# A change to a kernel

A Trainium2 kernel in raw Bass. Each change is traced through the code before it is run; then its result is given, and at the end why.

## The inputs

From the reference program:

~~~python
D_MODEL = 1024
BATCH = 1
SEQ = 512
DEPTH = 2
N_EVEN = (DEPTH + 1) // 2
N_ODD = DEPTH // 2
NORM_EPS = 1e-6
SSD_HEAD_DIM = 64
SSD_HEADS = 16
SSD_GROUPS = 2
SSD_HEADS_PER_GROUP = SSD_HEADS // SSD_GROUPS
SSD_STATE = 128
SSD_CHUNK = 128
CONV_WIDTH = 4
D_SSM = SSD_HEADS * SSD_HEAD_DIM
CONV_DIM = D_SSM + 2 * SSD_GROUPS * SSD_STATE
GLA_HEADS = 4
GLA_KEY_DIM = D_MODEL // 2
GLA_VAL_DIM = D_MODEL
GLA_HEAD_K = GLA_KEY_DIM // GLA_HEADS
GLA_HEAD_V = GLA_VAL_DIM // GLA_HEADS
GLA_GATE_RANK = 16
GLA_GATE_NORM = 16.0
GLA_CHUNK = 64
IN_SIZES = (D_SSM, CONV_DIM, SSD_HEADS, GLA_KEY_DIM, GLA_KEY_DIM, GLA_VAL_DIM, GLA_VAL_DIM, GLA_GATE_RANK)
IN_COLS = sum(IN_SIZES)
MIX_WIDTH = D_SSM + GLA_VAL_DIM
MLA_HEADS = 16
MLA_NOPE = 64
MLA_ROPE = 32
MLA_V = 64
MLA_Q_RANK = 384
MLA_KV_RANK = 256
ROPE_THETA = 10000.0
ATTN_BLOCK = 128
FFN_HIDDEN = -(-(8 * D_MODEL) // (3 * 256)) * 256
CHUNK = 64
N_MIXERS = 2
RET_HEADS = 4
RET_QK_DIM = 256
RET_V_DIM = 512
EPS = 1e-6
def setup_inputs(seed=0):
    out = dict(first_inputs(seed))
    for name, value in second_inputs(seed + 1).items():
        if name != "x":
            out[name + "_2"] = value
    return out
def setup_inputs(seed=0):
    import zlib
    import numpy as np
    out = dict(_drawn_inputs(seed))
    spreads = {}
    factors = {'ssd_norm': 3.488,
     'gla_norm': 5.521,
     'mix_norm_odd': 8.0,
     'q_lora_norm': 8.0,
     'kv_lora_norm': 8.0,
     'q_nope_norm': 8.0,
     'q_rope_norm': 8.0,
     'k_nope_norm': 8.0,
     'k_rope_norm': 8.0,
     'mix_norm_2': 3.027,
     'ffn_norm_2': 4.25,
     'ret_out_norm_2': 6.954,
     'sb_q_norm_2': 108.08,
     'sb_k_norm_2': 105.608}
    for name, (base, spread) in spreads.items():
        noise = np.random.default_rng([zlib.crc32(name.encode()), seed]).standard_normal(out[name].shape)
        drawn = base * np.exp(spread * noise) if base else spread * noise
        out[name] = jnp.asarray(drawn.astype(out[name].dtype))
    for name, factor in factors.items():
        out[name] = (out[name] * factor).astype(out[name].dtype)
    return out
~~~

## The kernel

This version passes the check below. Parts that the changes do not touch are left out, as marked.

~~~python
import itertools
from contextlib import ExitStack
import concourse.bass as bass
from concourse import mybir
ALU = mybir.AluOpType
ACT = mybir.ActivationFunctionType
F32 = mybir.dt.float32
F32R = mybir.dt.float32r
I32 = mybir.dt.int32
AX_X = mybir.AxisListType.X
P = 128
T = 512
TB = T // P
D = 1024
KD = D // P
EPS = 1e-6
CHUNK = 2048
HID = 2816
HALF = HID // P // 2
# ... lines 20 to 27 left out
LAYERS = ("ssd", "gla", "ffn0", "mla", "ffn1", "ret", "ffn2", "sb", "ffn3")
def constants():
    import numpy as np
    f = np.float32
    r = np.arange(P)
    c = {}
    c["ident"] = np.eye(P, dtype=f)
# ... lines 35 to 42 stand in the diff
    b = np.zeros((P, 96), f)
    b[:64, :64] = 1.0 / 64
    b[64:96, 64:96] = 1.0 / 32
    c["blk96"] = b
    rot = np.zeros((P, 96), f)
# ... lines 48 to 51 left out
    general = c
    t = np.arange(T)
    ssd = {"reset128": np.repeat((t % 128 != 0).astype(f)[None], P, 0)}
    gla = {"reset64": np.repeat((t % 64 != 0).astype(f)[None], P, 0)}
    pos = np.arange(T, dtype=f)
    inv = (f(1.0) / (f(10000.0) ** (np.arange(0, 32, 2, dtype=f) / f(32)))).astype(f)
    ang = (pos[None, :] * inv[:, None]).astype(f)
    cos = np.ones((P, T), f)
# ... lines 60 to 62 left out
    mla = {"mla_cos": cos, "mla_sin": sin}
    inv = (f(1.0) / (f(10000.0) ** (np.arange(0, 128, dtype=f) / f(128)))).astype(f)
    ang = (pos[None, :] * inv[:, None]).astype(f)
    ret = {"ret_cos": np.cos(ang).astype(f), "ret_sin": np.sin(ang).astype(f)}
    lg = np.log(1.0 - 2.0 ** (-5.0 - np.arange(RET_HEADS)))
# ... lines 68 to 74 stand in the diff
        at[name] = (n, a.shape[1])
        n += a.shape[1]
    return at, n
def block(w, rows, cols):
    a = w[rows, cols]
# ... lines 80 to 83 left out
    return np.concatenate(parts, axis=1)
def weight_chunks(i, layers):
    import numpy as np
    out = []
    def add(a):
# ... lines 89 to 213 left out
def build_program(nc, x_in, weights, general_in, param_in, phase_in, out, general_at, param_at, phase_at, layers):
# ... lines 215 to 219 left out
    with ExitStack() as stack:
        def sb(name, shape, dt=F32):
            return stack.enter_context(nc.sbuf_tensor(name, shape, dt))
        def sem(name):
            return stack.enter_context(nc.semaphore(name))
        x = sb("x", [P, KD, T])
        h_hi = sb("h_hi", [P, KD, T], F32R)
        h_lo = sb("h_lo", [P, KD, T], F32R)
        a_hi = sb("a_hi", [P, HALF, T], F32R)
        a_lo = sb("a_lo", [P, HALF, T], F32R)
        raw = sb("raw", [P, 2, CHUNK])
# ... lines 231 to 236 left out
        ps = stack.enter_context(nc.psum_tensor("ps", [P, 8, T], F32))
        def const(name):
            at, n = general_at[name]
            return gen[:, at:at + n]
        def param(name, k=0, n=1):
            at, _ = param_at[name]
            return par[:, bass.ds(at + k, n)]
        used = [0]
        def take(n, **shape):
            at = used[0]
            used[0] += n
            assert used[0] <= scratch_len, (used[0], scratch_len)
            v = scr[:, at:at + n]
            if shape:
                names = " ".join(shape)
                v = v.rearrange(f"p ({names} rest) -> p {names} rest", **shape)
            return v
        ident, ones = const("ident"), const("ones")
        s_gen = sem("constants_loaded")
        s_phase = sem("phase_constants_loaded")
# ... lines 257 to 260 left out
        s_split = sem("chunk_split")
        s_used = sem("chunk_used")
# ... lines 263 to 269 left out
        s_res = sem("x_tile_updated")
        s_gate = sem("ffn_gate_scaled")
        s_silu = sem("ffn_silu_ready")
        s_ffn = sem("ffn_hidden_ready")
# ... lines 274 to 285 left out
        phase_order = [name for name in layers if name in phase_at]
# ... lines 287 to 307 left out
        def weight(slot, kb, ncols, k, c0, n, base=0):
            s = slice(base + k * ncols + c0, base + k * ncols + c0 + n)
            return w_hi[:, slot, s], w_lo[:, slot, s]
        def features(pe, out_ap, slot, ncols, c0, n, kb=KD, base=0, hi=h_hi, lo=h_lo, k0=0,
                     ready=None):
            return product(pe, out_ap, [(*weight(slot, kb, ncols, k, c0, n, base), hi[:, k0 + k, :], lo[:, k0 + k, :])
                                        for k in range(kb)], ready)
        def features2(pe, banks, slot, ready, hi=h_hi, lo=h_lo):
            for k in range(KD):
                pe.wait_ge(*ready[k])
                for half, bank in enumerate(banks):
                    wh, wl = weight(slot, KD, 256, k, half * P, P)
                    for i, (a, b) in enumerate(((wh, hi[:, k, :]), (wh, lo[:, k, :]), (wl, hi[:, k, :]))):
                        mm = pe.matmul(ps[:, bank, :], a, b, start=(k == 0 and i == 0), stop=(k == KD - 1 and i == 2))
            return mm
        def tokens(pe, out_ap, slot, ncols, c0, n, tb):
            s = slice(tb * P, (tb + 1) * P)
            terms = []
            for k in range(KD):
                wh, wl = weight(slot, KD, ncols, k, c0, n)
                terms.append((h_hi[:, k, s], h_lo[:, k, s], wh, wl))
            return product(pe, out_ap, terms)
        used[0] = 0
        norm_rstd = take(T)
        norm_tmp = take(4 * T, b=4)
        base_norm = used[0]
        norm_sq = scr[:, scratch_len - 8 * T:scratch_len].rearrange("p (k t) -> p k t", k=8)
        used[0] = 0
# ... lines 336 to 340 left out
        used[0] = base_norm
# ... lines 342 to 344 left out
        def phase_const(stage, name):
            at, n = phase_at[stage][name]
            return phase_buf[:, at:at + n]
        used[0] = 0
# ... lines 349 to 351 left out
        used[0] = base_norm + 512
# ... lines 353 to 381 left out
        s_conv, s_convo = sem("ssd_conv_summed"), sem("ssd_conv_out")
        s_bt, s_btok, s_cb, s_cbm = sem("ssd_b_turned"), sem("ssd_b_tokens"), sem("ssd_cb"), sem("ssd_cb_masked")
        s_bcur = sem("ssd_group_b")
        s_z = sem("ssd_z_silu")
# ... lines 386 to 388 left out
        s_y4, s_ysq, s_ysum, s_yr = sem("ssd_y_gated"), sem("ssd_y_square"), sem("ssd_y_mean"), sem("ssd_y_rstd")
        s_gcopy = sem("ssd_cur_released")
        used[0] = 0
# ... lines 392 to 397 left out
        used[0] = keep_gk
# ... lines 399 to 417 left out
        used[0] = base_norm + 1024
# ... lines 419 to 422 left out
        used[0] = base_norm + 1024
# ... lines 424 to 434 left out
        used[0] = 0
# ... lines 436 to 445 left out
        s_ms, s_mx, s_mp, s_mT, s_mpt = (sem("mla_scores"), sem("mla_max"), sem("mla_exp"),
# ... lines 447 to 449 left out
        used[0] = 0
# ... lines 451 to 454 left out
        used[0] = base_norm + 3072
# ... lines 456 to 459 left out
        RW = [T - kb * P for kb in range(TB)]
        RO = [sum(RW[:kb]) for kb in range(TB)]
# ... lines 462 to 464 left out
        s_rs, s_rp = sem("ret_scores"), sem("ret_scores_decayed")
        s_ro, s_rsq, s_rsum, s_rr, s_rdone = (sem("ret_o"), sem("ret_square"), sem("ret_square_summed"),
                                            sem("ret_rstd"), sem("ret_head_done"))
        r_oo = [r_q[:, 0, :], r_q[:, 1, :], r_k[:, 0, :], r_k[:, 1, :]]
# ... lines 469 to 492 stand in the diff
        def _(sp):
            sp.dma_start(x[:, :, :], x_in).then_inc(s_x, 16)
            for at, n_pairs, pair in chunk_runs(layers):
                with sp.Fori(at, at + n_pairs) as i:
                    for slot, width in enumerate(pair):
                        sp.wait_ge(s_split, 2 * i + slot + 1)
                        sp.dma_start(raw[:, slot, 0:width],
                                     weights[bass.ds(2 * i + slot, 1), :, 0:width].rearrange("a p n -> p (a n)"))\
                          .then_inc(s_raw[slot], 16)
            sp.wait_ge(s_res, 8 * n_res + 2)
# ... lines 503 to 507 left out
        def _(pool):
            pool.sem_inc(s_split, 2)
            for at, n_pairs, pair in chunk_runs(layers):
                with pool.Fori(at, at + n_pairs) as i:
                    for slot, width in enumerate(pair):
                        pool.wait_ge(s_raw[slot], 16 * i + 16)
                        pool.wait_ge(s_used, 2 * i + slot + 1)
                        pool.sem_inc(s_begun, 1)
                        for piece in pieces(width):
                            ins = pool.tensor_copy(w_hi[:, slot, piece], raw[:, slot, piece])
                        ins.then_inc(s_hi, 1)
                        pool.wait_ge(s_hi, 2 * i + slot + 1)
                        for piece in pieces(width):
                            ins = pool.tensor_tensor(w_lo[:, slot, piece], raw[:, slot, piece],
                                                     w_hi[:, slot, piece].bitcast(F32), ALU.subtract)
                        ins.then_inc(s_split, 1)
        @block.tensor
        def _(pe):
            pe.sem_inc(s_used, 2)
# ... lines 527 to 534 left out
            def chunk_split(c):
                pe.wait_ge(s_split, c + 3)
            def h_ready(name):
                return {k: (s_h, 8 * norm_of[name] + k + 1) for k in range(KD)}
            def ffn(name):
                n = ffn_before[name]
                for half in range(2):
                    c0 = first_chunk[name] + 19 * half
                    u0 = HALF * (n + half)
                    def hidden(m, b, slot, ready=None):
                        chunk_split(c0 + m)
                        pe.wait_ge(s_ffn, u0 + m + 1)
                        if ready:
                            features2(pe, (b, 2 + b), slot, ready).then_inc(s_used, 1)
                            return
                        features(pe, ps[:, b, :], slot, 256, 0, P)
                        features(pe, ps[:, 2 + b, :], slot, 256, P, P).then_inc(s_used, 1)
# ... lines 552 to 557 left out
                    pe.wait_ge(s_ffn, u0 + HALF + 1)
# ... lines 559 to 573 left out
            def ssd(c0):
# ... lines 575 to 626 left out
                def mix(u, j):
                    ahead = j < 3
# ... lines 629 to 671 left out
                def proj_qk(hd):
                    chunk_split(c0 + 3 * hd)
                    pe.wait_ge(s_gqk, hd + 1)
                    features(pe, ps[:, 0, :], slot(hd, 0), 256, 0, P)
                    features(pe, ps[:, 1, :], slot(hd, 0), 256, P, P).then_inc(s_used, 1)
                def proj_v(hd, tb):
                    if tb == 0:
                        chunk_split(c0 + 3 * hd + 1)
                        pe.wait_ge(s_gv, hd + 1)
                    return tokens(pe, ps[:, 2 + tb // 2, (tb % 2) * 256:(tb % 2) * 256 + 256], slot(hd, 1), 256, 0, 256, tb)
# ... lines 682 to 743 left out
            def mla(c0):
# ... lines 745 to 753 left out
                for k in range(5):
                    bank = 6 if k < 3 else 7
# ... lines 756 to 759 left out
                def proj_q(u, j, e, ready=None):
                    if e == 0:
                        chunk_split(c0 + 3 + u)
                    features(pe, ps[b96, e, :], (c0 + 3 + j) % 2, 192, 96 * e, 96, kb=3,
                             ready=ready)
# ... lines 765 to 767 left out
                def proj_k(j):
                    product(pe, ps[:, 2, :], [(*kv_weights(j, k, 0), h_hi[:, 3 + k, :], h_lo[:, 3 + k, :])
                                              for k in range(2)])
                def proj_v(u, j):
                    pe.wait_ge(s_mv, u + 1)
                    for tb in range(TB):
                        s = slice(tb * P, (tb + 1) * P)
                        mm = product(pe, ps[:, 3, s], [(h_hi[:, 3 + k, s], h_lo[:, 3 + k, s], *kv_weights(j, k, P))
                                                       for k in range(2)])
                    mm.then_inc(s_used, 1)
                def means(u):
                    pe.wait_ge(s_mev, u + 1)
                    for e in range(2):
                        pe.matmul(ps[b96, e, :], const("blk96")[b96, :], m_sq[b96, e, :], start=True, stop=True)
                    pe.matmul(ps[:, 2, :], const("blk64"), m_sq[:, 2, :], start=True, stop=True).then_inc(s_mm, 1)
# ... lines 783 to 787 left out
                def scores(u, s):
                    e, qb = divmod(s, TB)
                    pe.wait_ge(s_mp, 8 * u + s + 1)
                    pe.matmul(ps[:, 4 + s % 2, 0:(qb + 1) * P], m_q[b96, e, qb * P:(qb + 1) * P],
                              m_k[b96, e, 0:(qb + 1) * P], start=True, stop=True).then_inc(s_ms, 1)
# ... lines 793 to 799 left out
                def weighted(u, e):
                    pe.wait_ge(s_mpt, 8 * u + 4 * e + 5)
                    if e == 0:
                        pe.wait_ge(s_mv, u + 2)
                        pe.wait_ge(s_mod, u + 1)
                    r = slice(64 * e, 64 * e + 64)
                    for qb in range(TB):
                        s = slice(qb * P, (qb + 1) * P)
                        for kb in range(qb + 1):
                            mm = pe.matmul(ps[:, 7, qb * P + 64 * e:qb * P + 64 * e + 64], m_pt[:, kb, s], m_v[:, kb, r],
                                           start=(kb == 0), stop=(kb == qb), skip_group_check=True)
                    mm.then_inc(s_mo, 1)
# ... lines 812 to 845 left out
                pe.matmul(ps[b96, 4, :], const("rot96")[b96, :], m_kx[b96, :], start=True, stop=True).then_inc(s_mkrot, 1)
# ... lines 847 to 856 left out
            def ret(c0, half):
                pe.wait_ge(s_res, 8 * (res_before["ret"] + half) + 2)
                def head(j):
# ... lines 860 to 864 left out
                    features2(pe, (0, 1), slot[0], h_ready("ret")).then_inc(s_used, 1)
# ... lines 866 to 868 left out
                    features(pe, ps[:, 3, :], slot[1], 256, P, P).then_inc(s_used, 1)
                    pe.wait_ge(s_rp, 4 * hd + 1)
                    pe.wait_ge(s_rsq, 4 * hd + 1)
                    for r in range(2):
# ... lines 873 to 876 left out
                        mm.then_inc(s_used, 1)
                    for r in range(2):
# ... lines 879 to 881 left out
                        features(pe, ps[:, 2 * r + 1, :], slot[4 + r], 256, P, P).then_inc(s_used, 1)
                    pe.wait_ge(s_rv, 2 * hd + 2)
                    for kb in range(TB):
                        if kb > 1:
                            pe.wait_ge(s_rp, 4 * hd + kb)
# ... lines 887 to 890 left out
                    def mean(v):
                        pe.wait_ge(s_rsq, 4 * hd + v + 2)
                        pe.matmul(ps[:, 3, :], ones, r_sq, start=(v == 0), stop=(v == 3)).then_inc(s_rsum, 1)
                    pe.wait_ge(s_rp, 4 * hd + 5)
                    pe.wait_ge(s_rg, 2 * hd + 3)
                    for v in range(4):
                        if v > 1:
                            pe.wait_ge(s_rsq, 4 * hd + v)
                        for kb in range(TB):
                            mm = pe.matmul(ps[:, 6 + v % 2, kb * P:T], r_v[:, kb, v * P:(v + 1) * P],
                                           r_p[:, RO[kb]:RO[kb] + RW[kb]], start=(kb == 0), stop=(kb == TB - 1),
                                           skip_group_check=True)
                        mm.then_inc(s_ro, 1)
                        if v:
                            mean(v - 1)
                    mean(3)
# ... lines 907 to 977 stand in the diff
            for name in layers:
                if has_norm(name) and not late_rstd(name):
                    norm(norm_of[name])
                if name.startswith("ffn"):
                    ffn(name)
                elif name == "ret":
                    for half in range(2):
                        c0 = first_chunk[name] + 16 * half
                        ret(c0, half)
                        residual(c0 + 12, res_before[name] + half, mix_before[name] + 8 * (half + 1))
                else:
                    {"ssd": ssd, "gla": gla, "mla": mla, "sb": stick}[name](first_chunk[name])
# ... lines 990 to 993 left out
        def _(act):
# ... lines 995 to 999 left out
            def settled():
                act.drain()
                return act
# ... lines 1003 to 1007 left out
            def load_phase(name):
                act.wait_ge(s_res, 8 * res_before[name] + 2)
                act.dma_start(phase_buf[:, 0:phase_len[name]], phase_in[name]).then_inc(s_phase, 16)
            def norm(name):
                n = norm_of[name]
                act.preload_act_table_set(LN_EXP)
                for k in range(KD):
                    act.wait_ge(s_res, 8 * (res_before[name] - 1) + k + 3 if res_before[name] else 2)
                    act.activation(norm_sq[:, k, :], x[:, k, :], ACT.Square).then_inc(s_sq, 1)
                    if late_rstd(name):
                        act.activation(h_hi[:, k, :], x[:, k, :], ACT.Copy, scale=param(gain_of[name], k)).then_inc(s_hh, 1)
# ... lines 1019 to 1024 left out
                for k in range(KD):
                    act.wait_ge(s_hn, 8 * early.index(name) + k + 1)
                    act.activation(h_hi[:, k, :], norm_tmp[:, k % 4, :], ACT.Copy).then_inc(s_hh, 1)
# ... lines 1028 to 1037 left out
            def wait_used(c):
                act.wait_ge(s_used, c + 3)
            def ssd(c0):
# ... lines 1041 to 1046 left out
                settled().activation(d_t2[0:16, :], d_t2[0:16, :], ACT.Ln, bias=1.0).then_inc(s_dt2, 1)
# ... lines 1048 to 1079 left out
            def gla(c0):
# ... lines 1081 to 1114 left out
            def mla(c0):
# ... lines 1116 to 1138 left out
                def rstds_exp():
                    settled().activation(m_r[0:96, 0:2, :], m_r[0:96, 0:2, :], ACT.Exp, scale=-0.5)
                    act.activation(m_r[:, 2, :], m_r[:, 2, :], ACT.Exp, scale=-0.5).then_inc(s_mr, 1)
                def v_copied(u):
                    act.wait_ge(s_mo, 2 * u + 1)
                    act.activation(m_v.rearrange("p t n -> p (t n)"), ps[:, 3, :], ACT.Copy).then_inc(s_mv, 1)
                def exps(u, s):
                    b, n = s % 2, (s % TB + 1) * P
                    act.wait_ge(s_mx, 8 * u + s + 1)
                    act.wait_ge(s_mT, 8 * u + s + 1)
                    act.activation(m_p[:, b, 0:n], ps[:, 4 + b, 0:n], ACT.Exp,
                                   bias=m_nb[:, b:b + 1], accum_out=m_rs[:, s // TB, s % TB:s % TB + 1]).then_inc(s_mp, 1)
                def copies(u, s):
# ... lines 1152 to 1154 left out
                    act.wait_ge(s_mT, 8 * u + s + 3)
# ... lines 1156 to 1182 left out
            def ret(c0, half):
                def head(j):
                    hd = 2 * half + j
                    c = c0 + 6 * j
                    for r in range(2):
                        act.drain()
                        wait_used(c + 2 + r)
                        act.activation(r_v[:, :, 256 * r:256 * r + 256],
                                       ps[:, 4 + 2 * r:6 + 2 * r, :].rearrange("p b (t n) -> p (b t) n", t=2),
                                       ACT.Copy).then_inc(s_rv, 1)
# ... lines 1193 to 1196 left out
                    for v in range(4):
                        act.wait_ge(s_ro, 4 * hd + v + 1)
                        act.wait_ge(s_rsum, 4 * hd + v + 1)
                        act.activation(r_sq, ps[:, 6 + v % 2, :], ACT.Square)
                        act.activation(r_oo[v], ps[:, 6 + v % 2, :], ACT.Copy).then_inc(s_rsq, 1)
                    act.drain()
                    act.wait_ge(s_rsum, 4 * hd + 5)
                    rstd(r_rstd, ps[:, 3, :], 1.0 / T).then_inc(s_rr, 1)
                with act.Fori(0, 2) as j:
# ... lines 1206 to 1249 stand in the diff
            for name in layers:
                if has_norm(name):
                    norm(name)
                else:
# ... lines 1254 to 1256 left out
                elif name == "ret":
                    for half in range(2):
                        ret(first_chunk[name] + 16 * half, half)
                else:
# ... lines 1261 to 1273 stand in the diff
            def wait_used(c):
                dve.wait_ge(s_used, c + 3)
            def settled():
                dve.drain()
                return dve
            def tile_of(buf, k):
                return buf[:, bass.ds(k, 1), :].rearrange("p a t -> p (a t)")
            def split(hi, lo, src):
# ... lines 1282 to 1284 left out
                return dve.tensor_tensor(lo, src, hi.bitcast(F32), ALU.subtract)
            def squares_added(n, k):
                dve.wait_ge(s_sq, 8 * n + k + 1)
                ins = settled().tensor_tensor(norm_sq[:, 0, :], norm_sq[:, 0, :], norm_sq[:, k, :], ALU.add)
                if k == KD - 3:
                    ins.then_inc(s_acc, 1)
            def gained_lo(name, k):
                dve.wait_ge(s_hh, 8 * norm_of[name] + k + 1)
                settled().scalar_tensor_tensor(h_lo[:, k, :], x[:, k, :], param(gain_of[name], k), h_hi[:, k, :].bitcast(F32),
                                               ALU.mult, ALU.subtract).then_inc(s_h, 1)
# ... lines 1295 to 1319 left out
            def ffn(name):
                for half in range(2):
                    c0 = first_chunk[name] + 19 * half
                    u0 = HALF * (ffn_before[name] + half)
                    def hidden(m, b):
# ... lines 1325 to 1333 left out
                        split(hi, lo, ffn_a).then_inc(s_ffn, 1)
# ... lines 1335 to 1356 left out
            def conv(bank, tile, n, slot):
# ... lines 1358 to 1361 left out
                for s in range(1, 4):
                    ins = settled().scalar_tensor_tensor(acc[:, s:], ps[:, bank, 0:T - s], w[3 - s], acc[:, s:],
                                                         ALU.mult, ALU.add)
                ins.then_inc(s_conv, 1)
            def ssd(c0):
# ... lines 1367 to 1371 left out
                settled().tensor_tensor_scan(d_cum[r, :], phase_const("ssd", "reset128")[r, :], d_t1[r, :], 0.0,
                                             ALU.mult, ALU.add).then_inc(s_cum, 1)
# ... lines 1374 to 1397 left out
                def segments(k):
                    dve.wait_ge(s_bc, k + 1)
                    for tb in range(TB):
                        s = slice(tb * P, (tb + 1) * P)
                        ins = dve.tensor_scalar(head_e[:, s], ps[:, 6, s], d_tok[:, 1, tb, bass.ds(k, 1)], 0.0,
# ... lines 1403 to 1413 left out
                def pair(g, u, j):
# ... lines 1415 to 1426 left out
                    for tb in range(1, TB - 1):
                        dve.drain()
                        for e in range(2):
                            s = slice(64 * e, 64 * e + 64)
                            ins = dve.scalar_tensor_tensor(prev[:, tb, s], prev[:, tb - 1, s],
# ... lines 1432 to 1462 left out
            def gla(c0):
# ... lines 1464 to 1473 left out
                    ins = dve.tensor_tensor_scan(g_cum[:, hh, :], phase_const("gla", "reset64"),
                                                 g_x[:, hh * T:(hh + 1) * T], 0.0, ALU.mult, ALU.add)
# ... lines 1476 to 1488 left out
                def mix(hd):
# ... lines 1490 to 1494 left out
                    for q in range(4):
                        dve.drain()
                        dve.wait_ge(s_gkv, 4 * hd + q + 1)
                        for c in range(2 * q, min(2 * q + 2, 7)):
# ... lines 1499 to 1501 left out
                            if c == 0:
                                ins = dve.tensor_copy(g_state[:, 1, :], kv)
                            else:
                                ins = dve.scalar_tensor_tensor(g_state[:, c + 1, :], g_state[:, c, :],
# ... lines 1506 to 1524 left out
            def mla(c0):
# ... lines 1526 to 1542 left out
                for e in range(2):
                    ins = dve.tensor_tensor(m_k[64:96, e, :], m_kx[64:96, :], m_csq[64:96, 3, :], ALU.add)
                ins.then_inc(s_mkdone, 1)
                def q_normed(u):
                    dve.drain()
                    dve.wait_ge(s_mr, u + 1)
                    for e in range(2):
                        ins = dve.scalar_tensor_tensor(m_raw[b96, e, :], m_raw[b96, e, :], m_qgain[b96, :],
# ... lines 1551 to 1571 left out
                def pair_scaled(u):
                    dve.drain()
                    dve.wait_ge(s_mp, 8 * u + 10)
# ... lines 1575 to 1581 left out
                def pair_out(u):
                    dve.drain()
                    dve.wait_ge(s_moT, u + 1)
                    dve.tensor_copy(m_of, ps[:, 7, :])
                    split(tile_of(a_hi, u), tile_of(a_lo, u), m_of).then_inc(s_mix, 1)
                    dve.drain().then_inc(s_mod, 1)
# ... lines 1588 to 1606 left out
            def ret(c0, half):
                if half == 0:
                    dve.wait_ge(s_phase, 16 * (phase_order.index("ret") + 1))
                cos, sin = phase_const("ret", "ret_cos"), phase_const("ret", "ret_sin")
                decay_at = phase_at["ret"]["decay0"][0]
                def head(j):
                    hd = 2 * half + j
                    c = c0 + 6 * j
                    for r, dst in enumerate((r_q, r_k)):
# ... lines 1616 to 1623 left out
                        dve.tensor_tensor(dst[:, 1, :], dst[:, 1, :], r_t[:, 1, :], ALU.add).then_inc(s_rq, 1)
                    for kb in range(TB):
                        dve.wait_ge(s_rs, 4 * hd + kb + 1)
                        dve.tensor_tensor(r_p[:, RO[kb]:RO[kb] + RW[kb]], ps[:, 4 + kb % 2, 0:RW[kb]],
                                          phase_buf[:, bass.ds(decay_at + T * hd, RW[kb])], ALU.mult).then_inc(s_rp, 1)
                    dve.wait_ge(s_rr, hd + 2)
                    dve.wait_ge(s_rg, 2 * hd + 3)
                    for v in range(4):
                        if v:
                            dve.drain()
                        dve.scalar_tensor_tensor(r_oo[v], r_oo[v], param("ret_norm", 4 * hd + v), r_rstd,
                                                 ALU.mult, ALU.mult)
                        settled().tensor_tensor(r_oo[v], r_oo[v], r_g[:, v, :], ALU.mult)
                        split(tile_of(a_hi, 4 * j + v), tile_of(a_lo, 4 * j + v), r_oo[v]).then_inc(s_mix, 1)
                    dve.drain().then_inc(s_rdone, 1)
                with dve.Fori(0, 2) as j:
# ... lines 1640 to 1680 stand in the diff
                    pair(i + 1, True, True)
                pair(7, True, False)
                pair_out(7)
            for name in layers:
# ... lines 1685 to 1688 left out
                elif name == "ret":
                    for half in range(2):
                        ret(first_chunk[name] + 16 * half, half)
                        residual(first_chunk[name] + 16 * half + 12, norm_after(name) if half else None)
                else:
                    {"ssd": ssd, "gla": gla, "mla": mla, "sb": stick}[name](first_chunk[name])
                    residual(first_chunk[name] + STAGE_CHUNKS[name] - 4, norm_after(name))
def kernel(**inputs):
    import numpy as np
    import concourse.bacc as bacc
# ... lines 1699 to 1705 stand in the diff
    param_at, _ = columns(params)
    phase_at = {k: columns(v)[0] for k, v in phases.items()}
    arrays = {
        "x_in": i["x"][0].reshape(T, KD, P).transpose(2, 1, 0),
        "weights": weight_chunks(i, LAYERS),
        "general": np.concatenate(list(general.values()), axis=1),
        "params": np.concatenate(list(params.values()), axis=1),
    }
    for k, v in phases.items():
# ... lines 1715 to 1717 left out
    ap = {k: nc.dram_tensor(k, a.shape, mybir.dt.from_np(a.dtype), kind="ExternalInput").ap() for k, a in arrays.items()}
# ... lines 1719 to 1723 left out
~~~

## The check

Each version is built for the chip and then run in the instruction-level simulator with its race detector on. The run must end, and the outputs must be finite and agree with the reference within bounds. A version can fail by a data race, a semaphore race, a deadlock, NaN or inf, wrong values, a read of memory that it has not written, or a refusal by the build. The simulator fills memory that was never written with NaN and refuses most reads of bytes that still belong to an earlier tile.

## Change 1, to the kernel above

~~~diff
--- before.py
+++ after.py
@@ -35,8 +35,6 @@
     c["ones"] = np.ones((P, P), f)
     c["blk64"] = (r[:, None] // 64 == r[None, :] // 64).astype(f)
     c["tri"] = (r[:, None] <= r[None, :]).astype(f)
-    c["strict"] = (r[:, None] < r[None, :]).astype(f)
-    c["later"] = (r[:, None] > r[None, :]).astype(f)
     c["lastrow"] = np.repeat((r == P - 1).astype(f)[:, None], P, 1)
     c["causal"] = np.where(r[None, :] <= r[:, None], 0.0, -1e38).astype(f)
     c["chunk64"] = ((r[:, None] <= r[None, :]) & (r[:, None] // 64 == r[None, :] // 64)).astype(f)
@@ -68,7 +66,9 @@
     i, j = t[None, :], r[:, None]
     for h in range(RET_HEADS):
         ret[f"decay{h}"] = np.where(i // 64 < j // 64, 0.0, np.exp(lg[h] * np.abs(i - j)) / 16.0).astype(f)
-    return general, ssd, gla, mla, ret
+    stick = {"sb_ident": np.eye(P, dtype=f), "sb_mask": np.where(r[:, None] < r[None, :], 0.0, -1e30).astype(f),
+             "sb_ones": np.full((P, P), -1.0, f), "sb_later": -(r[:, None] >= r[None, :]).astype(f)}
+    return general, ssd, gla, mla, ret, stick
 def columns(parts):
     at, n = {}, 0
     for name, a in parts.items():
@@ -469,24 +469,25 @@
         SBO = [0, 512, 1024, 896]
         SBW = [T - kb * P for kb in range(TB)]
         SBN = 1280
-        used[0] = base_norm
+        used[0] = base_norm + 512
         k_sq = take(2 * T, k=2)
         k_r = take(2 * T, k=2)
         k_q = take(T)
         k_k = take(T)
         k_vt = take(T)
         k_v = take(T)
-        k_l = take(SBN)
-        k_sp = take(SBN)
-        k_ls = take(SBN)
-        k_w = take(SBN)
+        k_l = take(2 * SBN, e=2)
         k_o = take(T)
         k_gain = take(1)
-        k_ps = ps[:, 3:6, :].rearrange("p b n -> p (b n)")
-        s_kev, s_kmean, s_kr, s_kqn = sem("sb_squares"), sem("sb_means"), sem("sb_rstd"), sem("sb_qk_normed")
-        s_kvt, s_kv = sem("sb_v_turned"), sem("sb_v_tokens")
-        s_kz, s_kl, s_ksp, s_klt, s_kt, s_kw, s_kwm = (sem("sb_z"), sem("sb_log"), sem("sb_softplus"), sem("sb_later"),
-                                                       sem("sb_log_weight"), sem("sb_exp"), sem("sb_weight"))
+        k_z = [ps[:, 3 * e:3 * e + 3, :].rearrange("p b n -> p (b n)") for e in range(2)]
+        k_hi, k_lo = [a[:, 8:11, :].rearrange("p k n -> p (k n)") for a in (a_hi, a_lo)]
+        k_ident, k_mask = k_hi[:, SBN:SBN + P], k_hi[:, SBN + P:SBN + 2 * P]
+        k_ones, k_later = k_lo[:, SBN:SBN + P], k_lo[:, SBN + P:SBN + 2 * P]
+        s_kpq, s_ksq, s_kraw, s_kmean = sem("sb_q_product"), sem("sb_squares"), sem("sb_qk_copied"), sem("sb_means")
+        s_kln, s_kr, s_kqn = sem("sb_q_mean_read"), sem("sb_rstd"), sem("sb_qk_normed")
+        s_kvc, s_kvt, s_kv = sem("sb_v_copied"), sem("sb_v_turned"), sem("sb_v_tokens")
+        s_kz, s_kl, s_ksp, s_klt, s_kw = (sem("sb_z"), sem("sb_log"), sem("sb_softplus_split"), sem("sb_log_weight"),
+                                          sem("sb_weight"))
         s_ko, s_kod = sem("sb_o"), sem("sb_pair_done")
         block = stack.enter_context(nc.Block())
         @block.sync
@@ -907,71 +908,91 @@
                 with pe.Fori(0, 2) as j:
                     head(j)
             def stick(c0):
-                def proj_qk(u):
-                    chunk_split(c0 + 2 * u)
-                    pe.wait_ge(s_kqn, u + 1)
-                    features2(pe, (0, 1), c0 % 2, h_ready("sb")).then_inc(s_used, 1)
-                def proj_v(u):
-                    chunk_split(c0 + 2 * u + 1)
-                    features(pe, ps[:, 2, :], (c0 + 1) % 2, P, 0, P).then_inc(s_used, 1)
-                def scores(n, e):
-                    r = slice(64 * e, 64 * e + 64)
-                    pe.wait_ge(s_kt, n + 1)
-                    for kb in range(TB):
-                        mm = pe.matmul(k_ps[:, SBO[kb]:SBO[kb] + SBW[kb]], k_k[r, kb * P:(kb + 1) * P],
-                                       k_q[r, kb * P:T], start=True, stop=True)
-                    mm.then_inc(s_kz, 1)
-                def later_sums(n):
-                    pe.wait_ge(s_ksp, n + 1)
-                    for kb in range(TB):
-                        for k2 in range(kb, TB):
-                            mm = pe.matmul(k_ps[:, SBO[kb] + (k2 - kb) * P:SBO[kb] + SBW[kb]],
-                                           const("later") if k2 == kb else ones,
-                                           k_sp[:, SBO[k2]:SBO[k2] + SBW[k2]], start=(k2 == kb),
-                                           stop=(k2 == TB - 1), skip_group_check=True)
-                    mm.then_inc(s_klt, 1)
-                def weighted(n, e):
-                    pe.wait_ge(s_kwm, n + 1)
-                    for kb in range(TB):
-                        mm = pe.matmul(ps[64 * e:64 * e + 64, 7, kb * P:T], k_v[:, kb * P + 64 * e:kb * P + 64 * e + 64],
-                                       k_w[:, SBO[kb]:SBO[kb] + SBW[kb]], start=(kb == 0), stop=(kb == TB - 1),
-                                       skip_group_check=True)
-                    mm.then_inc(s_ko, 1)
-                def means(u):
-                    pe.wait_ge(s_kev, u + 1)
-                    for k, bank in enumerate((6, 2)):
-                        mm = pe.matmul(ps[:, bank, :], const("blk64"), k_sq[:, k, :], start=True, stop=True)
-                    mm.then_inc(s_kmean, 1)
-                def turn_v(u):
-                    pe.wait_ge(s_kr, u + 1)
+                halves = [slice(64 * e, 64 * e + 64) for e in range(2)]
+                kb_order = (0, 1, 3, 2)
+                def proj_q(w):
+                    chunk_split(c0 + 2 * w)
+                    pe.wait_ge(s_kv, w)
+                    features(pe, ps[:, 6, :], c0 % 2, 256, 0, P).then_inc(s_kpq, 1)
+                def proj_k(w):
+                    pe.wait_ge(s_kod, w)
+                    features(pe, ps[:, 7, :], c0 % 2, 256, P, P).then_inc(s_used, 1)
+                def means(w):
+                    for k in range(2):
+                        pe.wait_ge(s_ksq, 2 * w + k + 1)
+                        pe.matmul(ps[:, 6 + k, :], const("blk64"), k_sq[:, k, :], start=True, stop=True).then_inc(s_kmean, 1)
+                def proj_v(w, part):
+                    if part == 0:
+                        chunk_split(c0 + 2 * w + 1)
+                        pe.wait_ge(s_kln, w + 1)
+                    for k in range(4 * part, 4 * part + 4):
+                        wh, wl = weight((c0 + 1) % 2, KD, P, k, 0, P)
+                        for i, (a, b) in enumerate(((wh, h_hi[:, k, :]), (wh, h_lo[:, k, :]), (wl, h_hi[:, k, :]))):
+                            mm = pe.matmul(ps[:, 6, :], a, b, start=(k == 0 and i == 0), stop=(k == KD - 1 and i == 2))
+                    if part == 1:
+                        mm.then_inc(s_used, 1)
+                def turn_v(w):
+                    pe.wait_ge(s_kvc, w + 1)
                     for tb in range(TB):
                         s = slice(tb * P, (tb + 1) * P)
                         mm = pe.transpose(ps[:, 6, s], k_vt[:, s], ident)
                     mm.then_inc(s_kvt, 1)
+                def scores(u):
+                    pe.wait_ge(s_kqn, u + 1)
+                    for kb in kb_order:
+                        for e, r in enumerate(halves):
+                            if kb == 0:
+                                pe.wait_ge(s_kw, 2 * u + e + 1)
+                            pe.matmul(k_z[e][:, SBO[kb]:SBO[kb] + SBW[kb]], k_k[r, kb * P:(kb + 1) * P],
+                                      k_q[r, kb * P:T], start=(kb != 3), stop=False, skip_group_check=True)
+                    for e in range(2):
+                        for kb in kb_order:
+                            mm = pe.matmul(k_z[e][:, SBO[kb]:SBO[kb] + P], k_ident, k_mask, start=False, stop=True,
+                                           skip_group_check=True)
+                        mm.then_inc(s_kz, 1)
+                def later_sums(u, e):
+                    pe.wait_ge(s_ksp, 2 * u + e + 1)
+                    for kb in range(TB):
+                        for k2 in range(kb, TB):
+                            for a in (k_hi, k_lo):
+                                mm = pe.matmul(k_z[e][:, SBO[kb] + (k2 - kb) * P:SBO[kb] + SBW[kb]],
+                                               k_later if k2 == kb else k_ones, a[:, SBO[k2]:SBO[k2] + SBW[k2]],
+                                               start=False, stop=True, skip_group_check=True)
+                    mm.then_inc(s_klt, 1)
+                def weighted(u, ahead):
+                    pe.wait_ge(s_kv, u + 1)
+                    if ahead:
+                        pe.wait_ge(s_kr, u + 2)
+                    else:
+                        pe.wait_ge(s_kod, u + 1)
+                    pe.wait_ge(s_kw, 2 * u + 4)
+                    for kb in range(TB):
+                        for e, r in enumerate(halves):
+                            mm = pe.matmul(ps[r, 7, kb * P:T], k_v[:, kb * P + 64 * e:kb * P + 64 * e + 64],
+                                           k_l[:, e, SBO[kb]:SBO[kb] + SBW[kb]], start=(kb == 0), stop=(kb == TB - 1),
+                                           skip_group_check=True)
+                    mm.then_inc(s_ko, 1)
                 def pair(u, ahead):
-                    if ahead:
-                        proj_qk(u + 1)
-                    later_sums(2 * u)
-                    scores(2 * u + 1, 1)
-                    if ahead:
-                        proj_v(u + 1)
-                    pe.wait_ge(s_kv, u + 1)
-                    pe.wait_ge(s_kod, u + 1)
-                    weighted(2 * u, 0)
-                    if ahead:
+                    scores(u)
+                    if ahead:
+                        proj_q(u + 1)
+                        proj_k(u + 1)
                         means(u + 1)
-                    later_sums(2 * u + 1)
+                    later_sums(u, 0)
+                    if ahead:
+                        proj_v(u + 1, 0)
+                    later_sums(u, 1)
+                    if ahead:
+                        proj_v(u + 1, 1)
+                    weighted(u, ahead)
                     if ahead:
                         turn_v(u + 1)
-                        pe.wait_ge(s_kqn, u + 3)
-                        scores(2 * u + 2, 0)
-                    weighted(2 * u + 1, 1)
-                proj_qk(0)
-                proj_v(0)
+                chunk_split(c0)
+                features2(pe, (6, 7), c0 % 2, h_ready("sb")).then_inc(s_used, 1)
                 means(0)
+                proj_v(0, 0)
+                proj_v(0, 1)
                 turn_v(0)
-                pe.wait_ge(s_kqn, 2)
-                scores(0, 0)
                 with pe.Fori(0, 7) as i:
                     pair(i, True)
                 pair(7, False)
@@ -1206,44 +1227,48 @@
                     head(j)
             def stick(c0):
                 act.preload_act_table_set(LN_EXP)
-                def squares(u):
-                    wait_used(c0 + 2 * u)
-                    act.activation(k_sq, ps[:, 0:2, :], ACT.Square)
-                def v_copied(u):
-                    wait_used(c0 + 2 * u + 1)
-                    act.activation(k_vt, ps[:, 2, :], ACT.Copy).then_inc(s_kev, 1)
-                def rstds(u):
-                    act.wait_ge(s_kmean, u + 1)
-                    act.activation(k_r[:, 0, :], ps[:, 6, :], ACT.Ln, scale=1.0 / 64, bias=EPS)
-                    act.activation(k_r[:, 1, :], ps[:, 2, :], ACT.Ln, scale=1.0 / 64, bias=EPS)
+                def squares(w):
+                    for k in range(2):
+                        act.wait_ge(s_kraw, 2 * w + k + 1)
+                        act.activation(k_sq[:, k, :], (k_q, k_k)[k], ACT.Square).then_inc(s_ksq, 1)
+                def rstds(w):
+                    act.wait_ge(s_kmean, 2 * w + 1)
+                    act.activation(k_r[:, 0, :], ps[:, 6, :], ACT.Ln, scale=1.0 / 64, bias=EPS).then_inc(s_kln, 1)
+                    act.wait_ge(s_kmean, 2 * w + 2)
+                    act.activation(k_r[:, 1, :], ps[:, 7, :], ACT.Ln, scale=1.0 / 64, bias=EPS)
                     settled().activation(k_r, k_r, ACT.Exp, scale=-0.5).then_inc(s_kr, 1)
-                def v_tokens(u):
-                    act.wait_ge(s_kvt, u + 1)
-                    act.wait_ge(s_ko, 2 * u + 1)
+                def v_copied(w):
+                    wait_used(c0 + 2 * w + 1)
+                    act.activation(k_vt, ps[:, 6, :], ACT.Copy).then_inc(s_kvc, 1)
+                def v_tokens(w):
+                    act.wait_ge(s_kvt, w + 1)
+                    act.wait_ge(s_ko, w + 1)
                     act.activation(k_v, ps[:, 6, :], ACT.Copy).then_inc(s_kv, 1)
-                def logs(n):
-                    act.wait_ge(s_kz, n + 1)
-                    act.activation(k_l, k_ps[:, 0:SBN], ACT.Abs)
-                    settled().activation(k_l, k_l, ACT.Exp, scale=-1.0)
-                    settled().activation(k_l, k_l, ACT.Ln, bias=1.0).then_inc(s_kl, 1)
-                def weights_exp(n):
-                    act.wait_ge(s_kt, n + 2)
-                    act.wait_ge(s_ko, n + 1)
-                    act.activation(k_w, k_ls, ACT.Exp).then_inc(s_kw, 1)
+                def logs(u, e):
+                    if e == 0:
+                        act.wait_ge(s_ko, u + 1)
+                    act.wait_ge(s_kz, 2 * u + e + 1)
+                    act.activation(k_l[:, e, :], k_z[e][:, 0:SBN], ACT.Abs)
+                    settled().activation(k_l[:, e, :], k_l[:, e, :], ACT.Exp, scale=-1.0)
+                    settled().activation(k_l[:, e, :], k_l[:, e, :], ACT.Ln, bias=1.0).then_inc(s_kl, 1)
+                def weights_exp(u, e):
+                    act.wait_ge(s_klt, 2 * u + e + 2)
+                    act.activation(k_l[:, e, :], k_z[e][:, 0:SBN], ACT.Exp).then_inc(s_kw, 1)
                 def pair(u, ahead):
-                    logs(2 * u)
-                    v_tokens(u)
-                    weights_exp(2 * u)
+                    logs(u, 0)
+                    logs(u, 1)
                     if ahead:
                         squares(u + 1)
-                    logs(2 * u + 1)
+                        rstds(u + 1)
+                    weights_exp(u, 0)
+                    weights_exp(u, 1)
                     if ahead:
                         v_copied(u + 1)
-                        rstds(u + 1)
-                    weights_exp(2 * u + 1)
+                        v_tokens(u + 1)
                 squares(0)
+                rstds(0)
                 v_copied(0)
-                rstds(0)
+                v_tokens(0)
                 with act.Fori(0, 7) as i:
                     pair(i, True)
                 pair(7, False)
@@ -1261,13 +1286,13 @@
                     {"ssd": ssd, "gla": gla, "mla": mla, "sb": stick}[name](first_chunk[name])
         @block.vector
         def _(dve):
-            for s in (s_ffn, s_res, s_convo, s_z, s_y4, s_ysum, s_mp, s_mT):
+            for s in (s_ffn, s_res, s_kw, s_convo, s_z, s_y4, s_ysum, s_mp, s_mT):
                 dve.sem_inc(s, 2)
             for s in (s_xdt, s_prev, s_dec, s_y, s_gcopy,
                       s_gqk, s_gv, s_ggs, s_gr, s_goc, s_gdone,
                       s_mv, s_mod, s_mpt, s_mo,
                       s_rr, s_rg, s_rp, s_rsq, s_rsum, s_rdone,
-                      s_kqn, s_kt, s_kod, s_ko):
+                      s_klt, s_kod, s_ko):
                 dve.sem_inc(s, 1)
             dve.wait_ge(s_gen, 32)
             dve.wait_ge(s_x, 16)
@@ -1640,41 +1665,51 @@
                     head(j)
             def stick(c0):
                 settled().tensor_scalar(k_gain, param("sb_q"), 0.125, None, ALU.mult)
-                def diagonals(buf):
-                    for kb in range(TB):
-                        d = buf[:, SBO[kb]:SBO[kb] + P]
-                        ins = dve.tensor_tensor(d, d, const("strict"), ALU.mult)
-                    return ins
-                def qk_normed(u):
-                    dve.wait_ge(s_kr, u + 1)
-                    dve.scalar_tensor_tensor(k_q, ps[:, 0, :], k_gain, k_r[:, 0, :], ALU.mult, ALU.mult)
-                    dve.scalar_tensor_tensor(k_k, ps[:, 1, :], param("sb_k"), k_r[:, 1, :], ALU.mult, ALU.mult)\
+                dve.wait_ge(s_phase, 16 * (phase_order.index("sb") + 1))
+                for dst, name in ((k_ident, "sb_ident"), (k_mask, "sb_mask"), (k_ones, "sb_ones"), (k_later, "sb_later")):
+                    dve.tensor_copy(dst, phase_const("sb", name))
+                def raw(w, k, first=False):
+                    if k or first:
+                        wait_used(c0 + 2 * w)
+                    else:
+                        dve.wait_ge(s_kpq, w)
+                        dve.wait_ge(s_kz, 2 * w)
+                    dve.tensor_copy((k_q, k_k)[k], ps[:, 6 + k, :]).then_inc(s_kraw, 1)
+                def qk_normed(w):
+                    dve.drain()
+                    dve.wait_ge(s_kr, w + 1)
+                    dve.scalar_tensor_tensor(k_q, k_q, k_gain, k_r[:, 0, :], ALU.mult, ALU.mult)
+                    dve.scalar_tensor_tensor(k_k, k_k, param("sb_k"), k_r[:, 1, :], ALU.mult, ALU.mult)\
                         .then_inc(s_kqn, 1)
+                def softplus(u, e):
+                    dve.wait_ge(s_kl, 2 * u + e + 1)
+                    dve.scalar_tensor_tensor(k_l[:, e, :], k_z[e][:, 0:SBN], 0.0, k_l[:, e, :], ALU.max, ALU.add)
+                def softplus_split(u, e):
+                    dve.drain()
+                    dve.wait_ge(s_klt, 2 * u + e + 1)
+                    dve.tensor_copy(k_hi[:, 0:SBN], k_l[:, e, :])
+                    settled().tensor_tensor(k_lo[:, 0:SBN], k_l[:, e, :], k_hi[:, 0:SBN].bitcast(F32), ALU.subtract)\
+                        .then_inc(s_ksp, 1)
                 def pair_out(u):
                     dve.drain()
-                    dve.wait_ge(s_ko, 2 * u + 3)
-                    dve.tensor_copy(k_o, ps[:, 7, :])
+                    dve.wait_ge(s_ko, u + 2)
+                    dve.tensor_copy(k_o, ps[:, 7, :]).then_inc(s_kod, 1)
                     split(tile_of(a_hi, u), tile_of(a_lo, u), k_o).then_inc(s_mix, 1)
-                    dve.drain().then_inc(s_kod, 1)
                 def pair(u, last_out, ahead):
-                    for e in range(2):
-                        n = 2 * u + e
-                        dve.drain()
-                        dve.wait_ge(s_kl, n + 1)
-                        dve.scalar_tensor_tensor(k_ls, k_ps[:, 0:SBN], 0.0, k_l, ALU.min, ALU.subtract)
-                        dve.scalar_tensor_tensor(k_sp, k_ps[:, 0:SBN], 0.0, k_l, ALU.max, ALU.add)
-                        dve.drain()
-                        diagonals(k_sp).then_inc(s_ksp, 1)
-                        if e == 0 and last_out:
-                            pair_out(u - 1)
-                        if e == 1 and ahead:
-                            qk_normed(u + 1)
-                        dve.drain()
-                        dve.wait_ge(s_klt, n + 1)
-                        dve.tensor_tensor(k_ls, k_ls, k_ps[:, 0:SBN], ALU.subtract).then_inc(s_kt, 1)
-                        dve.wait_ge(s_kw, n + 1)
-                        diagonals(k_w).then_inc(s_kwm, 1)
-                dve.drain()
+                    if last_out:
+                        pair_out(u - 1)
+                    softplus(u, 0)
+                    softplus_split(u, 0)
+                    if ahead:
+                        raw(u + 1, 0)
+                    softplus(u, 1)
+                    if ahead:
+                        raw(u + 1, 1)
+                    softplus_split(u, 1)
+                    if ahead:
+                        qk_normed(u + 1)
+                raw(0, 0, True)
+                raw(0, 1, True)
                 qk_normed(0)
                 pair(0, False, True)
                 with dve.Fori(0, 6) as i:
@@ -1699,7 +1734,7 @@
     from concourse.bass_utils import run_bass_kernel_spmd as run
     i = {k: np.asarray(v) for k, v in inputs.items()}
     general, *phases = constants()
-    phases = dict(zip(("ssd", "gla", "mla", "ret"), phases))
+    phases = dict(zip(("ssd", "gla", "mla", "ret", "sb"), phases))
     phases = {k: v for k, v in phases.items() if k in LAYERS}
     params = vector_params(i)
     general_at, _ = columns(general)
~~~

### Trace

1. Hunks in order.
- Constants: `strict` and `later` leave `general`; a fifth phase dict adds `sb_ident`, `sb_mask`, `sb_ones`, `sb_later`, 4*128 = 512 columns.
- Layout: start moves to `base_norm + 512`; `k_sp`, `k_ls`, `k_w` go; `k_l` is [P,2,1280]; `k_z[0]` is banks 0-2 and `k_z[1]` banks 3-5; `k_hi`/`k_lo` alias tiles 8-10 of `a_hi`/`a_lo`; new semaphores.
- PE: q, v and the q mean use bank 6; k, its mean and the output use bank 7; the mask and later sums accumulate onto the scores.
- ACT: squares from SBUF, logs per e, Exp straight from PSUM.
- DVE presets: `s_kw` +2, `s_klt`, `s_kod`, `s_ko` +1; `s_kqn` loses its preset.
- DVE: constant copies, `raw`, softplus and its split.
- Host: "sb" joins the phase names.

2. Space. `norm_rstd` 512 plus `norm_tmp` 2048 gives `base_norm` 2560. The new layout ends at 3072+1024+1024+4*512+2560+512+1 = 10241; the old one ended at 12289. It shrinks. `k_hi` has 3*512 = 1536 columns, and 1280+256 = 1536 exactly.

3. Does the sb phase load arrive before it is read, and clear of the stage's buffers? `take` begins at `base_norm + 512`, mirroring ret's `base_norm + 3072` for its 3072 constant columns. That fits a `phase_buf` starting at `base_norm`; its definition is left out, as is the `load_phase` call. DVE waits `16 * (phase_order.index("sb") + 1)` = 80, the fifth load.

4. Are tiles 8-10 of `a_hi` free when DVE copies constants there? The last ffn2 product reads all 11 tiles, and DVE reaches `stick` only after the ffn2 residual and sb norm. Within sb, `pair_out` writes tiles 0-7. PE first reads `k_ident` after `s_kqn` >= 1, and `qk_normed(0)` opens with `dve.drain()`, so the copies have finished. Source is fp32 and destination F32R, as with the `h_hi` copies.

5. PSUM bits in scores. kb order is 0,1,3,2. kb=1 starts at 512 with `start` true, clearing bank 1 (or 4) and writing 512..895; kb=3 writes 896..1023 without start, where the bits are clear, so it overwrites. kb=2 starts bank 2 alone. The Trainium skill's PSUM page gives this clearing as the whole 2 KiB bank by quadrant, so no kb=3 data precedes a clear. The mask and later sums then find set bits and add. All 1280 columns are written.

6. Could the two row tiles collide? Scores for e=0 use rows 0-63 into banks 0-2, e=1 rows 64-127 into banks 3-5: never one bank. Mask matmuls use all rows and overlap either row tile. In `weighted`, the halves share bank 7 by different column tiles, which that page permits.

7. Arithmetic. Mask: ident.T @ mask adds -1e30 where key >= query. There Abs is 1e30, Exp(-1e30) is 0, Ln(1) is 0, and max(z,0)+0 = 0, so masked softplus vanishes without the old `strict` product. `sb_later` is -(r >= c), so the diagonal block adds minus the softplus of the key itself and all later keys: z - softplus(z) equals the old min(z,0) - l. Widths: kb=1, k2=3 writes 512+256..896, 128 columns, against `SBW[3]` = 128. The final Exp of about -1e30 is 0. hi plus lo keeps the softplus close to fp32; for a large z the cancellation error stays near z times 2^-23. No inf or NaN source appears.

8. `s_kw`: preset 2. u=0 scores wait 1 and 2; u=3 wait 7 and 8, reached by six exps plus 2; u=7 wait 15 and 16. `weighted(u)` waits 2u+4, both current exps. So scores overwrite a bank only after ACT's last read, and that exp itself followed DVE's softplus read.

9. `k_l`: `logs(u,0)` waits `s_ko` >= u+1, preset 1, then `weighted(u-1)` gives u+1. DVE's in-place softplus waits `s_kl`. `weights_exp(u,e)` waits `s_klt` >= 2u+e+2, which `later_sums(u,e)` sets after `s_ksp`, after the DVE subtract read `k_l`. Closed for both halves.

10. `k_hi[:, 0:SBN]` has one copy for both e. `softplus_split(u,1)` waits `s_klt` >= 2u+2, the completion of `later_sums(u,0)`; for (0,0) the preset 1 suffices. The copy-to-subtract dependence has `settled()`.

11. Bank 6 cycle: `proj_q(w)` waits `s_kv` >= w, the read by `v_tokens(w-1)`. `raw(w,0)` waits `s_kpq` >= w; the initial product uses `wait_used`. The mean waits `s_ksq` 2w+1, behind the raw copy. `proj_v` waits `s_kln` >= w+1, the Ln read. `turn_v` waits `s_kvc`. Each writer follows its reader.

12. Bank 7 cycle: `proj_k(w)` waits `s_kod` >= w; at w=1 the preset serves, at w=2 `pair_out(0)` does. The mean waits `s_ksq` 2w+2, `weighted(u)` waits `s_kr` >= u+2, after the second Ln. Last pair: `s_kod` >= 8 = 1 + seven outputs (0 to 6). `pair_out(u)` waits `s_ko` >= u+2. Closed.

13. `k_q`/`k_k` reuse: `raw(u+1,0)` also waits `s_kz` >= 2u+2, both of `scores(u)`. `raw(u+1,1)` waits `proj_k(u+1)`, later on PE. In-place normalising waits `s_kr`, following ACT's squares. `k_r` is rewritten only after a mean that follows a later DVE raw copy. `k_v` waits `s_ko` >= w+1; `k_vt` is behind `s_kvt`.

14. Cycle test, u=0. scores(0) gives `s_kz` 1,2; ACT does both logs; DVE does softplus(0,0), its split, raw(1,0), softplus(0,1), raw(1,1), then blocks on `s_klt` 2. PE meanwhile runs proj_q(1), proj_k(1), means(1), served by ACT squares(1); later_sums(0,0) has `s_ksp` 1 and gives `s_klt` 2. DVE finishes split(0,1) and qk_normed(1); PE runs later_sums(0,1). ACT runs rstds(1), then both exps; weighted(0), v_copied(1), turn_v(1), v_tokens(1) follow. Pair 3 repeats with offsets; in pair 7 no ahead work is awaited, and `pair_out(7)` takes `s_ko` 9.

15. Chunk counts: qk and v each add one to `s_used` per pair, sixteen in total, alternating slots. `proj_v` stays open in bank 6 across `later_sums` in banks 3-5, so no start clears it.

16. Presets with two incrementing engines: ACT's first `s_kw` increment follows a chain through DVE, and PE's first `s_klt` follows `s_ksp`. The preset precedes them. `pair_out` keeps copy then `split`; split's opening lines are left out, but the printed mla `pair_out` has the same form.

17. Weighing: no fault found. Remaining doubt lies with fp32 scores and F32R terms accumulating together, where the Trainium skill does not say anything against it, and the omitted `load_phase` call. The riskiest new access is the shared `k_hi`/`k_lo` rewrite, closed by `dve.wait_ge(s_klt, 2 * u + e + 1)`. The forecast is a pass.

Verdict before the run: it passes the check (chance of passing: 86 in 100).

### Result

The version passed the check.

## Why change 1 passed

A near version failed with a data race:

~~~text
PsumBankConflict: PSUM bank conflict (core 0): Activation READ(ps) and the earlier DVE READ(ps) both use PSUM bank 6, partitions 0-31, and nothing orders them: the earlier instruction is DVE instruction #1303 and engine Activation is only synchronized with DVE instructions through #1297.
Prior Instruction I-11889 : DVE TensorCopy wait:S[chunk_used]>=195 out=[dt.float32@scr_set+5120:[[15522, 128], [1, 512]]] in=[dt.float32@ps_set+3072:[[4096, 128], [1, 512]]]  update:S[sb_qk_copied]++1
[cut]
~~~

From that version to this one:

~~~diff
--- before.py
+++ after.py
@@ -921,5 +921,4 @@
                     for k in range(2):
                         pe.wait_ge(s_ksq, 2 * w + k + 1)
-                        pe.wait_ge(s_kraw, 2 * w + k + 1)
                         pe.matmul(ps[:, 6 + k, :], const("blk64"), k_sq[:, k, :], start=True, stop=True).then_inc(s_kmean, 1)
                 def proj_v(w, part):
@@ -1229,11 +1228,8 @@
             def stick(c0):
                 act.preload_act_table_set(LN_EXP)
-                def squares(w, first=False):
+                def squares(w):
                     for k in range(2):
-                        if k or first:
-                            wait_used(c0 + 2 * w)
-                        else:
-                            act.wait_ge(s_kpq, w)
-                        act.activation(k_sq[:, k, :], ps[:, 6 + k, :], ACT.Square).then_inc(s_ksq, 1)
+                        act.wait_ge(s_kraw, 2 * w + k + 1)
+                        act.activation(k_sq[:, k, :], (k_q, k_k)[k], ACT.Square).then_inc(s_ksq, 1)
                 def rstds(w):
                     act.wait_ge(s_kmean, 2 * w + 1)
@@ -1270,5 +1266,5 @@
                         v_copied(u + 1)
                         v_tokens(u + 1)
-                squares(0, True)
+                squares(0)
                 rstds(0)
                 v_copied(0)
~~~

The weakest place was the evacuation of the q and k products from banks 6 and 7. The product is needed twice: DVE copies it to `k_q`/`k_k`, and the squares feed the means. In the near version ACT squared straight from `ps[:, 6 + k, :]` after `wait_used(c0 + 2 * w)` (for k=0 of a later pair, after `s_kpq` >= w), the same PE event that releases DVE's `raw`. Nothing ordered the two readers, and the message names that pair: an Activation READ of bank 6 against DVE's TensorCopy, which waits `chunk_used` >= 195 and increments `sb_qk_copied`.

The rule is on the PSUM skill page as well as in the message: two engines on one bank and quadrant at once collide, reads against reads included.

Here ACT runs `act.wait_ge(s_kraw, 2 * w + k + 1)` and reads `(k_q, k_k)[k]`, in SBUF. That one wait does two jobs. It lets ACT take the SBUF copy, which leaves DVE the only reader of the product. It also lets PE drop its own `s_kraw` wait, since `s_ksq` at 2w+k+1 can be reached only after the matching copy, so the mean cannot overwrite the bank early. DVE's normalising rewrite of `k_q` waits `s_kr`, which follows the squares.

On a chip. No chip run of this version is shown, and a pass in the simulator leaves that open.

The trace in hindsight. The forecast was right. Steps 11 and 13 decided it: the mean "behind the raw copy" through `s_ksq`, and squares read before the in-place normalising. The trace never stated that a second reader of bank 6 would itself conflict; it named `k_hi`/`k_lo` as riskiest.

Step 13's "`k_r` is rewritten only after a mean that follows a later DVE raw copy" holds: for k=0 the copy is `raw(u+1,0)`, which follows `qk_normed(u)` on DVE. 

Step 3 rested on the left-out `phase_buf` definition and `load_phase` call, step 16 on the opening of `split`. The pass settles, for the simulator, the phase loading and the mixed fp32 and F32R accumulation.

To carry over. When a PSUM result gains a second reader on another engine, check that a semaphore orders the two reads, or that the second takes the SBUF copy; both waiting on the same producer does not order them.
